# A change to a kernel

A Trainium2 kernel in Tile. Each change is traced through the code before it is run; then its result is given, and at the end why.

## The inputs

From the reference program:

~~~python
D_MODEL = 1024
BATCH = 1
SEQ = 512
DEPTH = 2
N_BRANCH = 4
BRANCH_WIDTH = 256
HEAD_DIM = 64
N_HEADS = BRANCH_WIDTH // HEAD_DIM
MLA_Q_RANK = 256
MLA_KV_RANK = 128
MLA_NOPE_DIM = 64
MLA_ROPE_DIM = 32
MLA_V_DIM = BRANCH_WIDTH // N_HEADS
ROPE_BASE = 10000.0
CONV_CH = BRANCH_WIDTH
CONV_WIDTH = 31
FORGET_BIAS_INIT = 3.0
Q_BLOCK = 128
N_GROUPS = 4
EXPERTS_PER_GROUP = 8
N_EXPERTS = N_GROUPS * EXPERTS_PER_GROUP
TOP_K = 2
EXPERT_FF = 256
ROW_BLOCK = 128
NORM_EPS = 1e-5
IN_SPLITS = (MLA_Q_RANK, MLA_KV_RANK, MLA_ROPE_DIM, 3 * BRANCH_WIDTH, 2 * CONV_CH, 3 * BRANCH_WIDTH, N_HEADS, N_BRANCH * D_MODEL)
N_IN = sum(IN_SPLITS)
kernel_name = 'hybrid_mla_stickbreak_conformer_fox_hiermoe'
~~~

The reference program's inputs, by name, type and shape:

~~~text
x: float32 [1, 512, 1024]
positions: int32 [1, 512]
w_in: float32 [2, 1024, 6564]
b_gate: float32 [2, 4096]
b_forget: float32 [2, 4]
mla_q_norm: float32 [2, 256]
mla_kv_norm: float32 [2, 128]
mla_w_uq: float32 [2, 256, 384]
mla_w_ukv: float32 [2, 128, 512]
conv_w: float32 [2, 31, 256]
conv_b: float32 [2, 256]
conv_ln_g: float32 [2, 256]
conv_ln_b: float32 [2, 256]
w_branch: float32 [2, 4, 256, 1024]
w_o: float32 [2, 1024, 1024]
ln1_g: float32 [2, 1024]
ln1_b: float32 [2, 1024]
w_router_group: float32 [2, 1024, 4]
b_router_group: float32 [2, 4]
w_router_expert: float32 [2, 1024, 32]
b_router_expert: float32 [2, 32]
w_exp_gate: float32 [2, 32, 1024, 256]
w_exp_up: float32 [2, 32, 1024, 256]
w_exp_down: float32 [2, 32, 256, 1024]
ln2_g: float32 [2, 1024]
ln2_b: float32 [2, 1024]
~~~

## The kernel

This version passes the check below. Parts that the changes do not touch are left out, as marked.

~~~python
from contextlib import ExitStack
import ml_dtypes
import numpy as np
import concourse.bass as bass
import concourse.tile as tile
from concourse import mybir
from concourse._compat import with_exitstack
F32 = mybir.dt.float32
F32R = mybir.dt.float32r
BF = mybir.dt.bfloat16
I32 = mybir.dt.int32
U32 = mybir.dt.uint32
AF = mybir.ActivationFunctionType
OP = mybir.AluOpType
# ... lines 15 to 18 left out
L = 2
S = 512
D = 1024
KD = D // 128
# ... lines 23 to 25 left out
NE = 32
SLOTS = 1024
CAP = 128
HALF = 64
LEAD, WIDE = 4, 4
UNITS = (NE - WIDE) // 2 + WIDE
OVER = 16
NO_ROW = 2048.0
BOUND = "offsets follow from counts of the router's choices, which add up to the number of slots"
C_ID, C_SUF, C_STRICT, C_STEP, C_PRE, C_MISC = 0, 128, 256, 384, 896, 928
# ... lines 36 to 46 left out
class Op:
    def __init__(self, f=None, h=None, l=None):
        self.f, self.h, self.l = f, h, l
# ... lines 50 to 52 left out
def consts_array():
# ... lines 54 to 75 left out
    key = np.where(e < LEAD, 2.0 ** 20 * (LEAD - e), 0) + NE - 1 - e
    c[:, C_KEY:C_KEY + NE] = key
    c[:NE, C_KEYC] = key
    c[:, C_WIN:C_WIN + 4] = CAP * np.arange(4)
    c[:, C_UNIT:C_UNIT + UNITS + OVER] = CAP * np.arange(UNITS + OVER)
# ... lines 81 to 89 left out
def mixer_moe_kernel(ctx: ExitStack, tc: tile.TileContext, a, out, dbg=None):
    nc = tc.nc
    PE, ACT, DVE, POOL, SP = nc.tensor, nc.scalar, nc.vector, nc.gpsimd, nc.sync
    consts = ctx.enter_context(tc.tile_pool(name="consts", bufs=1))
    small = ctx.enter_context(tc.tile_pool(name="small", bufs=2))
# ... lines 95 to 101 stand in the diff
    FILL, ROPE_AT = "kqag", 5
    ONACT, DVE_STATS = (), ((0,), (3,))
    HOT = POOL
    assert UNITS + OVER <= C_ROW - C_UNIT
    order = mybir.DependencyInfo(mybir.DependencyClass.NoSync, mybir.DependencyReason.DATA)
    table = dict(pre=None, users=[])
    def act(out_, in_, func, **kw):
        inst = ACT.activation(out_, in_, func, **kw)
        if func not in (AF.Copy, AF.Identity, AF.Abs, AF.Square):
            if table["pre"] is not None:
                tc.add_manual_dep(inst.ins, table["pre"].ins.name, order, reason="activation table")
            table["users"].append(inst)
# ... lines 114 to 123 left out
    def mm(o, x, y, start, stop):
        if x.h is not None and y.h is not None:
# ... lines 126 to 130 left out
    def group(o, pairs):
        for i, (x, y) in enumerate(pairs):
# ... lines 133 to 140 left out
        return ps.tile([128, 512], F32, name="ps_" + tag, tag=tag, bufs=bufs)
    def ps_mm():
        return pbank("mm", 3)
    def ps_s():
        return pbank("s", 2)
    def ps_t():
        return pbank("t", 1)
    def ps_p():
        return pbank("p", 1)
# ... lines 150 to 170 stand in the diff
            self.todo, self.have, self.issued, self.limit, self.queue = [], [], 0, 1 << 30, SP
        def add(self, src):
            self.todo.append(src)
        def buffer(self):
            return self.pl.tile([128, self.width], F32, name=self.tag, tag=self.tag, bufs=self.bufs)
        def fill(self):
            while self.todo and len(self.have) < self.bufs - 1 and self.issued < self.limit:
                self.issued += 1
                src = self.todo.pop(0)
                if callable(src):
                    src = src()
                n = src.shape[-1]
                r = self.buffer()
                self.queue.dma_start(r[:, :n], src)
                self.have.append(r[:, :n])
        def get(self):
            self.fill()
            r = self.have.pop(0)
            self.fill()
            return r
    def split_chunk(pl, src, width, bufs):
        n = src.shape[-1]
        h = pl.tile([128, width], F32R, name="wh", tag="wh", bufs=bufs)
        l = pl.tile([128, width], F32R, name="wl", tag="wl", bufs=bufs)
        split(h[:, :n], l[:, :n], src)
        return h[:, :n], l[:, :n]
    def split_group(pl, raw, c):
        nk = raw.shape[-1] // c // 2
        hs = []
        for q in range(2):
            h, l = split_chunk(pl, raw[:, q * nk * c:(q + 1) * nk * c], GC, HLB)
            hs.append((h.rearrange("p (k c) -> p k c", c=c), l.rearrange("p (k c) -> p k c", c=c)))
        return lambda k, c0, c1: Op(h=hs[k // nk][0][:, k % nk, c0:c1], l=hs[k // nk][1][:, k % nk, c0:c1])
    def weave(main, *fillers):
        done = [0] * len(fillers)
        for i, f in enumerate(main):
# ... lines 207 to 232 left out
    raws.limit = 1
# ... lines 234 to 243 left out
    raws.limit = 1 << 30
# ... lines 245 to 249 left out
    bfc = consts.tile([128, 5, 128], BF, name="bfc")
    SP.dma_start(bfc, a["consts_bf"])
    id_b, caus_b, diag_b, pre_b = (bfc[:, j] for j in range(4))
    suf_r = consts.tile([128, 128], F32R, name="suf_r")
    act(suf_r, neg_suf, AF.Copy)
    ones_b = consts.tile([128, 128], BF, name="ones_b")
# ... lines 256 to 261 left out
    x1_dram = dram.tile([S, D], F32, name="x1_dram")
# ... lines 263 to 265 left out
    def mixer(l, wpool_, wts, raws, xpool, xh, xl, par, ready):
        X = Op(h=xh, l=xl)
# ... lines 268 to 322 left out
        def pv(py, hh, kt, v, h, t, first, last):
            PE.matmul(py[hh * 64:hh * 64 + 64, kt * 128:], v_get(v, kt, h), t, start=first, stop=last,
                      skip_group_check=True)
# ... lines 326 to 348 left out
        class sticks:
            def __init__(self, v):
                self.v, self.items = v, [(h, kt) for h in range(4) for kt in (3, 2, 1, 0)]
                self.pz, self.e, self.hl, self.at, self.acc, self.py = {}, {}, {}, {}, {}, {}
# ... lines 353 to 531 left out
        def ev_sbk(c, p):
            sbl.append(ap.tile([128, S], F32R, name="sbl", tag="u", bufs=UB))
# ... lines 534 to 681 left out
        class projection:
            def __init__(self, evac, c=256, widths=(128, 128)):
                self.evac, self.c, self.widths, self.w = evac, c, widths, []
# ... lines 685 to 718 left out
        at = max(at_k + 6, 10)
# ... lines 720 to 722 left out
        at = max(at + 1, at_q + 6)
# ... lines 724 to 727 left out
        with tc.manual_schedule():
            use_table("natural_log_exp_and_others")
            table["pre"] = None
            for i in range(max(20, at)):
                z, u = divmod(i, 4)
                first, loads = [], mid[i]
# ... lines 734 to 783 left out
        R = routing(rp)
        xsrc = a["x"] if l == 0 else x_dram
        r = []
        for t in range(4):
            r.append(rp.tile([128, D], F32, name="r", bufs=4))
# ... lines 789 to 797 left out
        wf = rp.tile([128, KD, 36], F32, name="wf")
        ws = rp.tile([128, 2, 36], F32, name="ws")
        st, mv, pw, pc, pl, xt = {}, {}, {}, {}, {}, {}
        def evac(t, hf, p):
            rv = r[t][:, hf * 512:(hf + 1) * 512]
            DVE.scalar_tensor_tensor(rv, rv, ALPHA, p, op0=OP.mult, op1=OP.add)
            if hf == 0:
                st[t] = small.tile([128, 2, 6], F32, name="st", bufs=4)
# ... lines 806 to 811 left out
        def normalize(t):
            evac(t, 1, pw.pop(t))
            m = mv[t] = small.tile([128, 4], F32, name="mv", bufs=4)
            DVE.bn_aggr(m[:, 0:2], st[t])
# ... lines 816 to 818 left out
        def columns(t):
            pc[t] = [ps_y(), ps_mm()] if t % 2 else [ps_s(), ps_s()]
            for k in range(KD):
                PE.transpose(pc[t][k // 4][:, k % 4 * 128:k % 4 * 128 + 128], r[t][:, k * 128:(k + 1) * 128], ident)
        def scaled(t):
            xt[t] = rp.tile([128, KD, 128], F32, name="xt", bufs=2)
            for k in range(KD):
                pk, gk, bk = (pc[t][k // 4][:, k % 4 * 128:k % 4 * 128 + 128], par[:, P_L1G + k:P_L1G + k + 1],
                              par[:, P_L1B + k:P_L1B + k + 1])
                if t == 3 and k < 4:
                    DVE.tensor_scalar(xt[t][:, k], pk, gk, bk, op0=OP.mult, op1=OP.add)
                else:
                    act(xt[t][:, k], pk, AF.Identity, scale=gk, bias=bk)
        def router(t):
            pl[t] = ps_t()
            for k in range(KD):
                PE.matmul(pl[t][:, :36], xt[t][:, k], wr[:, k], start=k == 0, stop=k == KD - 1)
        def logits(t):
            DVE.tensor_tensor(R.lg[:, t, :36], pl[t][:, :36], br, op=OP.add)
        def affine(t, eng=POOL, queue=POOL):
            eng.tensor_tensor(r[t], r[t], lng, op=OP.mult)
            eng.tensor_tensor(r[t], r[t], lnb, op=OP.add)
            queue.dma_start(x1_dram[t * 128:(t + 1) * 128], r[t])
        def fold_norm():
            for q, at in ((1, P_L1B), (0, P_L1G)):
                DVE.tensor_tensor(wf, wr, bc(par[:, at:at + KD, None], [128, KD, 36]), op=OP.mult)
                DVE.tensor_reduce(ws[:, q], wf.rearrange("p k n -> p n k"), axis=AX.X, op=OP.add)
        def fold_sums():
            p = ps_p()
            PE.matmul(p[:, :72], ones_n, ws.rearrange("p q n -> p (q n)"), start=True, stop=True)
            DVE.tensor_copy(ws[:, 0], p[:, :36])
            DVE.tensor_tensor(ws[:, 1], br, p[:, 36:72], op=OP.subtract)
# ... lines 851 to 865 stand in the diff
            act(m[:, 2:3], m[:, 1:2], AF.Sqrt, bias=eps_t)
            DVE.reciprocal(m[:, 2:3], m[:, 2:3])
        def raw_logits(t):
            lg = R.lg[:, t, :36]
            DVE.scalar_tensor_tensor(lg, ws[:, 0], mv[t][:, 0:1], pl[t][:, :36], op0=OP.mult, op1=OP.add)
            DVE.scalar_tensor_tensor(lg, lg, mv[t][:, 2:3], ws[:, 1], op0=OP.mult, op1=OP.add)
        def raw_affine(t):
            m, lo, hi = mv[t], slice(0, 512), slice(512, 1024)
            DVE.scalar_tensor_tensor(m[:, 3:4], m[:, 0:1], -1.0, m[:, 2:3], op0=OP.mult, op1=OP.mult)
            DVE.scalar_tensor_tensor(r[t][:, lo], r[t][:, lo], m[:, 0:1], lng[:, lo], op0=OP.subtract, op1=OP.mult)
            DVE.scalar_tensor_tensor(r[t][:, lo], r[t][:, lo], m[:, 2:3], lnb[:, lo], op0=OP.mult, op1=OP.add)
# ... lines 877 to 883 stand in the diff
        for q in range(2):
            raw = raws.get()
            for c in range(2):
                wo.append(wo_chunk(wts, HLB, raw[:, c * 1024:(c + 1) * 1024]))
        for t in range(4):
            evac(t, 0, po[t])
        project(0, 0, KD)
        normalize(0)
        fold_norm()
        project(1, 0, KD)
# ... lines 894 to 901 left out
        project(2, 4, KD)
        router(0)
# ... lines 904 to 906 left out
        logits(0)
        R.choose(0)
        columns(2)
        affine(2)
        scaled(2)
# ... lines 912 to 931 stand in the diff
            for c in range(2):
                for j in range(2):
# ... lines 934 to 955 stand in the diff
    def bc(x, shape):
        return x.to_broadcast(shape)
    class routing:
        def __init__(self, rp):
            U = lambda name, shape, dt=F32: rp.tile([128] + list(shape), dt, name=name)
            T = lambda name, shape, dt=F32: small.tile([128] + list(shape), dt, name=name, bufs=1)
            self.lg = T("lg", [4, 40])
            DVE.memset(self.lg[:, :, 36:], NEG)
            self.g8, self.e8 = T("g8", [4, 8]), T("e8", [4, 8])
            self.gi, self.ei = U("gi", [4, 8], U32), U("ei", [4, 8], U32)
            self.gsel, self.ml = U("gsel", [4, 4]), U("ml", [2, NE])
# ... lines 967 to 972 stand in the diff
            for t in ts:
                DVE.max(self.g8[:, t], lg[:, t, 32:])
            for t in ts:
                DVE.max_index(self.gi[:, t], self.g8[:, t], lg[:, t, 32:])
            for t in ts:
                DVE.tensor_tensor(self.gsel[:, t], num4, bc(self.gi[:, t, 0:1], [128, 4]), op=OP.not_equal)
            for t in ts:
                DVE.scalar_tensor_tensor(self.ml[:, t % 2].rearrange("p (g j) -> p g j", j=8),
                                         bc(self.gsel[:, t, :, None], [128, 4, 8]), NEG,
                                         lg[:, t, :32].rearrange("p (g j) -> p g j", j=8), op0=OP.mult, op1=OP.add)
            for t in ts:
                DVE.max(self.e8[:, t], self.ml[:, t % 2])
            for t in ts:
                DVE.max_index(self.ei[:, t], self.e8[:, t], self.ml[:, t % 2])
            n, w = len(ts), slice(ts[0], ts[-1] + 1)
            for dst, op in ((self.oo, OP.is_equal), (self.lt, OP.is_gt)):
                DVE.tensor_tensor(dst[:, :, w], bc(num32[:, None, None], [128, 2, n, NE]),
                                  bc(self.ei[:, w, 0:2, None], [128, n, 2, NE]).rearrange("p t q e -> p q t e"), op=op)
            for q, src in enumerate((self.oo, self.lt)):
                DVE.tensor_tensor(self.ob[:, q, w], src[:, 0, w], src[:, 1, w], op=OP.add)
        def count(self, t):
            ob = self.ob[:, 0, t]
            if t == 0:
                self.pr = ps_p()
            prv = self.pr[:, :128].rearrange("p (t e) -> p t e", e=NE)
            PE.matmul(prv[:, t], pre_b, ob, start=t == 0, stop=False, skip_group_check=True)
# ... lines 999 to 1004 stand in the diff
            pc = self.pc = ps_y()[:, :128]
            for t in range(4):
                PE.matmul(pc[:32], self.ob[:, 0, t], ones_b, start=t == 0, stop=t == 3)
        def slots(self, rp, scratch):
            T = lambda name, shape, dt=F32: rp.tile([128] + list(shape), dt, name=name)
            num8 = cst[:, C_MISC + 4:C_MISC + 12]
            tokid = cst[:, C_MISC + 56:C_MISC + 64].rearrange("p (w t) -> p w t", t=4)
# ... lines 1012 to 1018 stand in the diff
            PE.matmul(pst[:, 32:64], cnb[:32], ident[:32, :32], start=True, stop=True)
            prod = scratch[:, :8 * NE].rearrange("p (q t e) -> p q t e", t=4, e=NE)
            DVE.tensor_tensor(prod, self.oo, bc(prv[:, None], [128, 2, 4, NE]), op=OP.mult)
            slot = T("slot", [2, 4])
            DVE.tensor_reduce(slot, prod, axis=AX.X, op=OP.add)
            hi = T("hi", [2, 4, 1])
            DVE.tensor_scalar(hi[:, :, :, 0], slot, 63.5, TO_128, op0=OP.subtract, op1=OP.add)
            low = T("low", [2, 4])
            DVE.scalar_tensor_tensor(low, hi[:, :, :, 0], TO_128, slot, op0=OP.subtract, op1=OP.subtract)
            hone = T("hone", [2, 4, 8])
            DVE.scalar_tensor_tensor(hone.rearrange("p q t h -> p (q t) h"),
                                     bc(hi.rearrange("p q t o -> p (q t) o"), [128, 8, 8]), TO_128,
                                     bc(num8[:, None, :], [128, 8, 8]), op0=OP.subtract, op1=OP.is_equal)
            hval = T("hval", [2, 4, 2, 8], BF)
# ... lines 1033 to 1039 stand in the diff
                    for w in range(2):
                        PE.matmul(pt_[:, :8], rone[:, q, t], hval[:, q, t, w], start=q + t + w == 0,
                                  stop=q + t + w == 5)
            toki = small.tile([128, 8], I32, name="toki")
            DVE.tensor_copy(toki, pt_[:, :8])
            self.pst = pst
            self.prs = self.ep.tile([128, 4, NE], F32, name="prs", bufs=1)
            ACT.copy(self.prs, prv)
            self.oos = self.ep.tile([128, 2, 4, NE], BF, name="oos", bufs=1)
            DVE.tensor_copy(self.oos, self.oo)
            return toki
        def plan(self):
            T = lambda name, n: self.kp.tile([128, n], F32, name=name, bufs=1)
            tb, c = self.tb, self.cnb[:NE, 0:1]
            off_r, cnt_r = tb[:NE, 0], tb[:NE, 1]
            io = cst[:NE, C_MISC + 16:C_MISC + 48]
            col = T("plan", 16)[:NE]
            rank, full, cap, base, off, exc, nwin, ovw, end, ecol = (col[:, j:j + 1] for j in range(10))
            vb = col[:, 10:11]
            rows = col[:, 11:14]
            m32 = T("m32", NE)[:NE]
            key = T("key", NE)[:NE]
            keyc = T("keyc", 1)[:NE]
# ... lines 1063 to 1065 left out
            DVE.tensor_reduce(rank, m32, axis=AX.X, op=OP.add)
            perm = T("perm", NE)[:NE]
            DVE.tensor_scalar(perm, io, rank, None, op0=OP.is_equal)
            DVE.tensor_tensor(m32, cnt_r, neg_suf[:NE, :NE], op=OP.mult)
            DVE.tensor_reduce(off, m32, axis=AX.X, op=OP.add)
            DVE.scalar_tensor_tensor(off, off, -1.0, c, op0=OP.mult, op1=OP.subtract)
            DVE.tensor_scalar(base, rank, float(LEAD), 0.0, op0=OP.subtract, op1=OP.max)
            DVE.tensor_scalar(full, base, float(WIDE), float(HALF), op0=OP.min, op1=OP.mult)
            DVE.scalar_tensor_tensor(base, rank, float(HALF), full, op0=OP.mult, op1=OP.add)
            DVE.tensor_scalar(cap, rank, float(LEAD), float(HALF), op0=OP.is_ge, op1=OP.mult)
            DVE.tensor_scalar(full, rank, float(LEAD + WIDE), None, op0=OP.is_lt)
            DVE.tensor_tensor(cap, cap, full, op=OP.mult)
            DVE.tensor_scalar(cap, cap, float(HALF), None, op0=OP.add)
            DVE.tensor_tensor(exc, c, cap, op=OP.subtract)
            w4 = T("w4", 4)[:NE]
            DVE.tensor_scalar(w4, cst[:NE, C_WIN:C_WIN + 4], exc, None, op0=OP.is_lt)
            DVE.tensor_reduce(nwin, w4, axis=AX.X, op=OP.add)
            DVE.tensor_copy(ecol, cst[:NE, C_MISC + 56:C_MISC + 57])
            p = ps_t()
            PE.matmul(p[:NE, 128:129], cst[:NE, C_PRE:C_PRE + NE], nwin, start=True, stop=True)
            PE.matmul(p[0:1, 0:NE], ecol, perm, start=True, stop=True)
# ... lines 1087 to 1092 stand in the diff
            DVE.tensor_scalar(s2, io[:, :OVER], end, None, op0=OP.is_lt)
            DVE.tensor_tensor(sel, sel, s2, op=OP.mult)
            DVE.tensor_tensor(rows[:, 1:2], off, cap, op=OP.add)
            DVE.scalar_tensor_tensor(vb, ovw, -float(CAP), rows[:, 1:2], op0=OP.mult, op1=OP.add)
            DVE.tensor_tensor(rows[:, 0:1], base, off, op=OP.subtract)
            DVE.tensor_tensor(rows[:, 2:3], cap, base, op=OP.add)
            DVE.scalar_tensor_tensor(rows[:, 2:3], ovw, float(CAP), rows[:, 2:3], op0=OP.mult, op1=OP.subtract)
            DVE.tensor_scalar(rows[:, 2:3], rows[:, 2:3], float(UNITS * CAP), None, op0=OP.add)
            dg = self.kp.tile([128, 3, NE], F32, name="dg", bufs=1)[:NE]
            for k in range(3):
                DVE.tensor_scalar(dg[:, k], ident[:NE, :NE], rows[:, k:k + 1], -1.0, op0=OP.mult, op1=OP.mult)
            p = ps_t()
            PE.matmul(p[0:1, 0:OVER], ecol, sel, start=True, stop=True)
# ... lines 1106 to 1121 stand in the diff
            DVE.tensor_tensor(o, o, row(2), op=OP.mult)
            DVE.tensor_tensor(q, self.prs, row(0), op=OP.add)
            DVE.tensor_tensor(o, o, q, op=OP.add)
            prod = T("rowp", [2, 4, NE])
            DVE.tensor_tensor(prod, self.oos, bc(o[:, None], [128, 2, 4, NE]), op=OP.mult)
            row8 = T("row8", [2, 4])
            DVE.tensor_reduce(row8, prod, axis=AX.X, op=OP.add)
            n = UNITS + OVER
            hi, low = T("rhi", [8, 1]), T("rlow", [8])
            r8 = row8.rearrange("p q t -> p (q t)")
            DVE.tensor_scalar(hi[:, :, 0], r8, 63.5, TO_128, op0=OP.subtract, op1=OP.add)
            DVE.scalar_tensor_tensor(low, hi[:, :, 0], TO_128, r8, op0=OP.subtract, op1=OP.subtract)
            hone = T("rhone", [8, n], BF)
            DVE.scalar_tensor_tensor(hone, bc(hi, [128, 8, n]), TO_128,
                                     bc(cst[:, None, C_UNIT:C_UNIT + n], [128, 8, n]), op0=OP.subtract, op1=OP.is_equal)
            hv = T("rhv", [2, 8, n], BF)
            DVE.tensor_tensor(hv[:, 0], hone, bc(cst[:, C_ROW:C_ROW + 8, None], [128, 8, n]), op=OP.mult)
            DVE.tensor_scalar(hv[:, 1], hone, cst[:, C_ROW + 8:C_ROW + 9], None, op0=OP.mult)
            one = T("rone2", [8, 128], BF)
            p = ps_t()
            for j in range(8):
                DVE.tensor_scalar(one[:, j], bfc[:, 4], low[:, j:j + 1], 0.0, op0=OP.add, op1=OP.is_equal)
                for w in range(2):
                    PE.matmul(p[:, :n], one[:, j], hv[:, w, j], start=j + w == 0, stop=j + w == 8)
            rowi = self.kp.tile([128, n], I32, name="rowi")
            DVE.tensor_scalar(rowi, p[:, :n], -1.0, NO_ROW, op0=OP.mult, op1=OP.add)
            self.rowi = rowi
        def weigh(self):
            tb = self.tb = self.kp.tile([128, 2, NE], F32, name="tb", bufs=1)
            DVE.tensor_copy(tb, self.pst[:, :64].rearrange("p (q e) -> p q e", e=NE))
            self.ge = self.kp.tile([128, 4, 4], F32, name="ge", bufs=1)
            self.d2 = self.kp.tile([128, 4, 1], F32, name="d2", bufs=1)
            DVE.tensor_tensor(self.ge, self.lg[:, :, 32:36], bc(self.g8[:, :, 0:1], [128, 4, 4]), op=OP.subtract)
            DVE.tensor_tensor(self.d2, self.e8[:, :, 1:2], self.e8[:, :, 0:1], op=OP.subtract)
        def weigh_exp(self):
            ACT.preload_act_table_set("exp_and_others")
            table.update(pre=None, users=[])
            act(self.ge, self.ge, AF.Exp)
            act(self.d2, self.d2, AF.Exp)
            ACT.preload_act_table_set("silu_and_others")
            table.update(users=[])
    def moe(l, R, toki, manual, epool, ring, est, gs):
        regs = R.regs
# ... lines 1165 to 1171 stand in the diff
        st = {}
        nxt = []
        w1 = small.tile([128, 4, 1], F32, name="w1")
        w2 = small.tile([128, 4, 1], F32, name="w2")
# ... lines 1176 to 1178 left out
        def at(j, engines):
            return val(j, engines, NE - 1)
        units = [(r, r + 1) for r in range(0, LEAD, 2)]
        pairs = [(r, r + 1) for r in range(LEAD + WIDE, NE, 2)]
        for i in range(WIDE):
            units += [(LEAD + i,)] + pairs[i * len(pairs) // WIDE:(i + 1) * len(pairs) // WIDE]
        wide = lambda u: len(units[u]) == 1
        row0 = lambda r: r * HALF + HALF * min(max(r - LEAD, 0), WIDE)
        def expert(r, what, c):
            if r < LEAD:
                return a[what][l, r, :, c * 2048:(c + 1) * 2048]
            def f():
                e = val(slice(r, r + 1), (ENG.SP,), NE - 1)
                return a[what][l][bass.ds(e, 1), :, c * 2048:(c + 1) * 2048].rearrange("o p c -> p (o c)")
            return f
        for i, u in enumerate(units):
            if i >= LEAD // 2:
# ... lines 1196 to 1213 stand in the diff
                off = val(slice(NE + r, NE + r + 1), (eng,), SLOTS)
                op(xw[:, :, j * HALF:(j + 1) * HALF], xs[:, :, bass.ds(off + plus if plus else off, HALF)])
            st[u] = dict(X=xw)
        def gemm(u, c):
            s_ = st[u]
            if c == 0:
                s_["p"] = ps_mm()
                s_["w"] = []
            if c % 2 == 0:
                s_["w"] = [est.get().rearrange("p (k n) -> p k n", n=512) for r in units[u]]
            for k in (2 * c, 2 * c + 1):
                for h, w in zip(halves(u), s_["w"]):
                    PE.matmul(s_["p"][h], s_["X"][:, k, h], w[:, k % 4], start=k == 0, stop=k == KD - 1,
                              skip_group_check=True)
        def hidden(key):
            s_ = st[key]
            p = s_["p"]
            sg = xb.tile([128, 256], F32, name="sg", tag="sg", bufs=2)
            act(sg, p[:, :256], AF.Silu)
            DVE.tensor_tensor(sg, sg, p[:, 256:512], op=OP.mult)
            s_["sg"] = sg
        def hidden_t(key):
            s_ = st[key]
            pt = ps_t()
            for c in range(2):
                PE.transpose(pt[:, c * 128:(c + 1) * 128], s_["sg"][:, c * 128:(c + 1) * 128], ident)
            ht = xb.tile([128, 2, 128], F32, name="ht", tag="ht", bufs=2)
            act(ht, pt[:, :256].rearrange("p (c n) -> p c n", n=128), AF.Copy)
            s_["ht"] = ht
        def evict(ob, hf, p):
            if hf:
                DVE.tensor_copy(ob[:, 512:], p)
            else:
                table["last"] = ACT.activation(ob[:, :512], p, AF.Copy)
        def scatter(ob, idx):
            POOL.indirect_dma_start(out=ys_dram[:, :], out_offset=bass.IndirectOffsetOnAxis(ap=idx, axis=0),
                                    in_=ob, in_offset=None, bounds_check=SLOTS - 1, oob_is_err=False)
        def down(u):
            s_ = st.pop(u)
            ws = [est.get().rearrange("p (c n) -> p c n", n=D) for r in units[u]]
            ob = xb.tile([128, D], F32, name="ob", tag="ob", bufs=2)
            for hf in range(2):
                p = ps_s()
                for c in range(2):
                    for h, w in zip(halves(u), ws):
                        PE.matmul(p[h], s_["ht"][:, c, h], w[:, c, hf * 512:(hf + 1) * 512], start=c == 0, stop=c == 1,
                                  skip_group_check=True)
                evict(ob, hf, p)
            i = row0(units[u][0]) // CAP
            scatter(ob, R.rowi[:, i:i + 1])
        def weigh():
            gsum = small.tile([128, 4, 1], F32, name="gsum", bufs=1)
            DVE.tensor_reduce(gsum[:, :, 0], R.ge, axis=AX.X, op=OP.add)
            DVE.tensor_scalar(w1, R.d2, 1.0, None, op0=OP.add)
            DVE.tensor_tensor(w1, w1, gsum, op=OP.mult)
            DVE.reciprocal(w1, w1)
            DVE.tensor_tensor(w2, R.d2, w1, op=OP.mult)
        x1, ln = [], []
        def last_loads(name):
            if name == "nxt" and l + 1 == L:
                return
            dst = ring.last([128, 2, D], name)
            if name == "x1":
                t = len(x1)
                x1.append(dst)
                SP.dma_start(dst, x1_dram[t * 256:(t + 1) * 256].rearrange("(t p) d -> p t d", p=128))
            elif name == "ln":
                ln.append(dst)
                SP.dma_start(dst[:, 0], a["ln2_g"][l:l + 1].to_broadcast([128, D]))
                SP.dma_start(dst[:, 1], a["ln2_b"][l:l + 1].to_broadcast([128, D]))
            else:
                dst = dst.rearrange("p a d -> p (a d)")
                SP.dma_start(dst, mixer_weights(l + 1)[len(nxt)])
                nxt.append(dst)
        gs += [xb.tile([128, D], F32, name="g", tag="ob", bufs=2) for j in range(2)] + gs[:2]
        def gather(j):
# ... lines 1290 to 1303 stand in the diff
                    PE.transpose(p[:, k * 128:(k + 1) * 128], gs[j][:, (hf * 4 + k) * 128:(hf * 4 + k + 1) * 128],
# ... lines 1305 to 1324 stand in the diff
                if u + 1 < UNITS:
                    gemm(u + 1, c)
                if c == 1:
                    hidden_t(u)
            if u + 1 < UNITS:
                hidden(u + 1)
            down(u)
            for name in (LOADS_END if l + 1 == L else LOADS).get(UNITS - u, ()):
# ... lines 1333 to 1336 left out
        nv = nc.values_load(regs[0:1, 2 * NE + 2 * OVER:2 * NE + 2 * OVER + 1], min_val=0, max_val=OVER,
                            skip_runtime_bounds_check_because=BOUND)
        with tc.For_i(0, nv, 1) as j:
            v = val(bass.ds(j + 2 * NE + OVER, 1), (ENG.DVE,), SLOTS)
            ev = val(bass.ds(j + 2 * NE, 1), (ENG.SP,), NE - 1)
            xw = xa.tile([128, KD, CAP], F32, name="xw", tag="xw", bufs=2)
            DVE.tensor_copy(xw, xs[:, :, bass.ds(v, CAP)])
            oi = xb.tile([128, 1], I32, name="oi")
            DVE.tensor_copy(oi, R.rowi[:, bass.ds(j + UNITS, 1)])
            p = ps_mm()
            for c in range(4):
                w = xa.tile([128, 2, 512], F32, name="ow", tag="xw", bufs=2)
                SP.dma_start(w.rearrange("p k n -> p (k n)"),
                             a["w_gu"][l][bass.ds(ev, 1), :, c * 1024:(c + 1) * 1024].rearrange("o p c -> p (o c)"))
                for k in range(2):
                    PE.matmul(p, xw[:, 2 * c + k], w[:, k], start=c + k == 0, stop=c + k == 4)
            st["o"] = dict(p=p)
            hidden("o")
            hidden_t("o")
            ht = st.pop("o")["ht"]
            po = [ps_s(), ps_s()]
            for c in range(2):
                w = xa.tile([128, D], F32, name="ow", tag="xw", bufs=2)
                SP.dma_start(w, a["w_dn"][l][bass.ds(ev, 1), :, c * D:(c + 1) * D].rearrange("o p c -> p (o c)"))
                for hf in range(2):
                    PE.matmul(po[hf], ht[:, c], w[:, hf * 512:(hf + 1) * 512], start=c == 0, stop=c == 1)
            ob = xb.tile([128, D], F32, name="ob", tag="ob", bufs=2)
# ... lines 1364 to 1369 left out
    def combine(l, dst, w1, w2, xp, ln, nxt, ring, epool):
# ... lines 1371 to 1375 left out
        def add(t, q):
            DVE.scalar_tensor_tensor(x2[t], yt[t][:, q], (w1, w2)[q][:, t], x2[t], op0=OP.mult, op1=OP.add)
        def stats(t):
# ... lines 1379 to 1385 left out
            st = small.tile([128, 2, 6], F32, name="st", bufs=4)
# ... lines 1387 to 1419 left out
        with tc.manual_schedule():
# ... lines 1421 to 1427 left out
            if not last:
# ... lines 1429 to 1434 left out
                X = Op(h=dst[1], l=dst[2])
# ... lines 1436 to 1479 left out
def layout(inp):
# ... lines 1481 to 1510 left out
    kp = lambda v: v.reshape(L, NE, KD, 128, 256).transpose(0, 1, 3, 2, 4)
# ... lines 1512 to 1545 left out
~~~

## The check

Each version is built for the chip and then run in the instruction-level simulator with its race detector on. The run must end, and the outputs must be finite and agree with the reference within bounds. A version can fail by a data race, a semaphore race, a deadlock, NaN or inf, wrong values, a read of memory that it has not written, or a refusal by the build. The simulator fills memory that was never written with NaN and refuses most reads of bytes that still belong to an earlier tile. Tile gives a tile its slot at its first write; tiles of one tag take their slots in the order in which the code first writes them, while other ready work may be reordered; a deadlock over slots is found when the kernel is built.

## Change 1, to the kernel above

~~~diff
--- before.py
+++ after.py
@@ -95,7 +95,7 @@
     ps = ctx.enter_context(tc.tile_pool(name="ps", bufs=2, space=PSUM))
     dram = ctx.enter_context(tc.tile_pool(name="dram", bufs=1, space=DRAM))
     MR, HLB, UB = 2, 4, 28
-    ER, ER2 = 11, 4
+    ER, ER2 = 9, 4
     N_T0 = 42
     LOADS = {4: ("x1",), 3: ("x1", "nxt"), 2: ("nxt", "ln")}
     LOADS_END = {4: ("x1",), 3: ("x1",), 2: ("ln",)}
@@ -150,21 +150,18 @@
     def ps_y():
         return pbank("y", 1)
     class Ring:
-        def __init__(self, first, n):
-            self.parts, self.at = [(first, n)], 0
-        def more(self, pl, n):
-            assert self.at <= self.parts[0][1]
-            self.parts.append((pl, n))
+        def __init__(self):
+            self.cycle, self.at, self.bufs = [], 0, {}
+        def more(self, pl, tag, n):
+            self.cycle += [(pl, tag)] * n
+            self.bufs[tag] = n
         def last(self, shape, name):
-            pl, n = self.parts[0]
-            return pl.tile(shape, F32, name=name, tag="er0", bufs=n)
+            return self.one(self.cycle[0], shape, name)
+        def one(self, part, shape, name):
+            return part[0].tile(shape, F32, name=name, tag=part[1], bufs=self.bufs[part[1]])
         def tile(self, shape, name):
-            at = self.at % sum(n for _, n in self.parts)
-            self.at += 1
-            for i, (pl, n) in enumerate(self.parts):
-                if at < n:
-                    return pl.tile(shape, F32, name=name, tag="er%d" % i, bufs=n)
-                at -= n
+            self.at = self.at % len(self.cycle) + 1
+            return self.one(self.cycle[self.at - 1], shape, name)
     class Stream:
         def __init__(self, pl, tag, bufs, width):
             self.pl, self.tag, self.bufs, self.width = pl, tag, bufs, width
@@ -851,15 +848,16 @@
         def raw_columns(t, hf):
             if hf == 0:
                 xt[t] = rp.tile([128, KD, 128], F32, name="xt", bufs=2)
-            p = ps_mm() if hf else ps_y()
+                pc[t] = [ps_y(), ps_mm()]
+            p = pc[t][hf]
             for k in range(4):
                 PE.transpose(p[:, k * 128:k * 128 + 128], r[t][:, (hf * 4 + k) * 128:(hf * 4 + k + 1) * 128], ident)
             act(xt[t][:, hf * 4:hf * 4 + 4], p.rearrange("p (k c) -> p k c", c=128), AF.Copy)
         def raw_router(t, hf):
             if hf == 0:
-                pl[t] = ps_s()
+                pl[t] = pl[t - 1][:, 64:]
             for k in range(hf * 4, hf * 4 + 4):
-                PE.matmul(pl[t][:, :36], xt[t][:, k], wf[:, k], start=k == 0, stop=k == KD - 1)
+                PE.matmul(pl[t][:, :36], xt[t][:, k], wf[:, k], start=k == 0, stop=k == KD - 1, skip_group_check=True)
         def raw_stats(t):
             m = mv[t] = small.tile([128, 4], F32, name="mv", bufs=4)
             DVE.bn_aggr(m[:, 0:2], st[t])
@@ -877,7 +875,18 @@
             act(r[t][:, hi], r[t][:, hi], AF.Identity, scale=m[:, 2:3], bias=m[:, 3:4])
             POOL.tensor_tensor(r[t][:, hi], r[t][:, hi], lng[:, hi], op=OP.mult)
             POOL.tensor_tensor(r[t][:, hi], r[t][:, hi], lnb[:, hi], op=OP.add)
-            SP.dma_start(x1_dram[t * 128:(t + 1) * 128], r[t])
+            POOL.dma_start(x1_dram[t * 128:(t + 1) * 128], r[t])
+        def lead(t):
+            m = small.tile([128, LEAD, 1], F32, name="lm", bufs=2)
+            DVE.scalar_tensor_tensor(m[:, :, 0], R.rank(t), 1.0, R.ob[:, 0, t, :LEAD], op0=OP.add, op1=OP.mult)
+            one = R.ep.tile([128, LEAD, HALF], F32, name="lone", bufs=2)
+            DVE.tensor_tensor(one, bc(bfc[:, 4, None, 1:HALF + 1], [128, LEAD, HALF]), bc(m, [128, LEAD, HALF]),
+                              op=OP.is_equal)
+            if t == 0:
+                R.lead.extend((ps_s(), ps_s(), ps_mm(), ps_mm()))
+            for k in range(KD):
+                PE.matmul(R.lead[k // 2][:, k % 2 * 256:k % 2 * 256 + 256], r[t][:, k * 128:(k + 1) * 128],
+                          one.rearrange("p e j -> p (e j)"), start=t + k % 2 == 0, stop=t == 3, skip_group_check=True)
         manual = tc.manual_schedule()
         manual.__enter__()
         wo = []
@@ -912,20 +921,19 @@
         router(1)
         raw_columns(3, 0)
         project(3, 4, KD)
-        logits(1)
-        R.choose(1)
+        router(2)
         R.count(0)
-        R.count(1)
         for p in (fpool, ypool, mpool):
             close(p)
         epool, ep = pool("est", "right")
         R.ep = ep
-        ring = Ring(ep, ER)
-        est = Stream(ep, "er", ER + ER2 - 1, 2048)
+        ring = Ring()
+        ring.more(ep, "er0", ER)
+        est = Stream(ep, "er", ER + ER2 + 1, 2048)
         est.buffer = lambda: ring.tile([128, 2048], "er")
         gs = []
         for n in range(2):
-            g = ring.tile([128, 2, D], "g")
+            g = ep.tile([128, 2, D], F32, name="g", tag="er2", bufs=2)
             DVE.memset(g[:, 0, :1], 0.0)
             gs += [g[:, 0], g[:, 1]]
         for e in range(0, LEAD, 2):
@@ -934,22 +942,31 @@
                     est.add(a["w_gu"][l, e + j, :, c * 2048:(c + 1) * 2048])
         for j in range(2):
             est.add(a["w_dn"][l, j])
+        for j in range(2, 4):
+            est.add(a["w_dn"][l, j])
         est.queue = SP
-        est.limit = ER - 2
+        est.limit = ER
         est.fill()
         evac(3, 1, pw.pop(3))
         raw_stats(3)
-        router(2)
+        raw_router(3, 0)
         raw_columns(3, 1)
-        raw_router(3, 0)
         raw_router(3, 1)
+        logits(1)
+        logits(2)
+        R.choose(1, 2)
+        R.count(1)
+        R.count(2)
+        lead(0)
+        raw_logits(3)
+        R.choose(3)
         raw_affine(3)
-        logits(2)
-        raw_logits(3)
-        R.choose(2, 3)
-        R.count(2)
         R.count(3)
+        R.totals()
+        lead(1)
+        lead(2)
         toki = R.slots(rp, lng)
+        lead(3)
         for p in (rpool, wpool_):
             close(p)
         return R, toki, manual, epool, ring, est, gs
@@ -967,6 +984,9 @@
             self.oo, self.lt, self.ob = U("oo", [2, 4, NE], BF), U("lt", [2, 4, NE], BF), U("ob", [2, 4, NE], BF)
             self.regs = T("regs", [100], I32)[:1]
             DVE.memset(self.regs, 0)
+            self.lead = []
+        def rank(self, t):
+            return self.pr[:, 128 + t * LEAD:128 + (t + 1) * LEAD]
         def choose(self, *ts):
             num4, num32 = cst[:, C_MISC + 12:C_MISC + 16], cst[:, C_MISC + 16:C_MISC + 48]
             lg = self.lg
@@ -999,6 +1019,9 @@
             if t < 3:
                 PE.matmul(prv[:, t + 1:], ones_b, bc(ob[:, None], [128, 3 - t, NE]), start=False, stop=False,
                           skip_group_check=True)
+                PE.matmul(self.pr[:, 128 + (t + 1) * LEAD:128 + 4 * LEAD].rearrange("p (t e) -> p t e", e=LEAD), ones_b,
+                          bc(ob[:, None, :LEAD], [128, 3 - t, LEAD]), start=False, stop=False, skip_group_check=True)
+            PE.matmul(self.rank(t), pre_b, ob[:, :LEAD], start=False, stop=False, skip_group_check=True)
             PE.matmul(prv, ones_b, bc(self.ob[:, 1, t, None], [128, 4, NE]), start=False, stop=t == 3,
                       skip_group_check=True)
         def totals(self):
@@ -1012,7 +1035,6 @@
             io = bfc[:, 4]
             prv = self.pr[:, :128].rearrange("p (t e) -> p t e", e=NE)
             cnb = self.cnb = small.tile([128, 128], F32, name="cnb", bufs=1)
-            self.totals()
             ACT.copy(cnb[:32], self.pc[:32])
             pst = ps_t()
             PE.matmul(pst[:, 0:32], cnb[:32], cst[:32, C_PRE:C_PRE + 32], start=True, stop=True)
@@ -1033,7 +1055,7 @@
             for w in range(2):
                 HOT.tensor_tensor(hval[:, :, :, w], hone, bc(tokid[:, w, None, :, None], [128, 2, 4, 8]), op=OP.mult)
             rone = T("rone", [2, 4, 128], BF)
-            pt_ = ps_mm()
+            pt_ = ps_y()
             for q in range(2):
                 for t in range(4):
                     DVE.tensor_scalar(rone[:, q, t], io, low[:, q, t:t + 1], 0.0, op0=OP.add, op1=OP.is_equal)
@@ -1087,6 +1109,10 @@
             PE.matmul(p[0:1, NE:2 * NE], off, perm, start=True, stop=True)
             DVE.tensor_copy(self.regs[:, 0:2 * NE], p[0:1, 0:2 * NE])
             DVE.tensor_copy(ovw, p[:NE, 128:129])
+            self.parts = io, ecol, nwin, ovw, end, off, cap, base, vb, rows
+        def left_over(self):
+            io, ecol, nwin, ovw, end, off, cap, base, vb, rows = self.parts
+            T = lambda name, n: self.kp.tile([128, n], F32, name=name, bufs=1)
             DVE.tensor_tensor(end, ovw, nwin, op=OP.add)
             sel, s2 = T("sel", OVER)[:NE], T("sel2", OVER)[:NE]
             DVE.tensor_scalar(sel, io[:, :OVER], ovw, None, op0=OP.is_ge)
@@ -1106,16 +1132,15 @@
             PE.matmul(p[0:1, OVER:2 * OVER], vb, sel, start=True, stop=True)
             PE.matmul(p[0:1, 2 * OVER:2 * OVER + 1], nwin, one_c[:NE], start=True, stop=True)
             PE.matmul(p[:, 128:128 + 3 * NE], ones_n[:NE], dg.rearrange("p k e -> p (k e)"), start=True, stop=True)
-            self.ovp = p
-        def rows(self):
-            p = self.ovp
-            T = lambda name, shape, dt=F32: self.kp.tile([128] + list(shape), dt, name=name, bufs=1)
-            bt = T("bt", [3, NE])
-            ov = T("ov", [2 * OVER + 1])[:1]
+            bt = self.bt = self.kp.tile([128, 3, NE], F32, name="bt", bufs=1)
+            ov = self.kp.tile([128, 2 * OVER + 1], F32, name="ov", bufs=1)[:1]
             DVE.tensor_copy(bt, p[:, 128:128 + 3 * NE].rearrange("p (k e) -> p k e", e=NE))
             DVE.tensor_copy(ov, p[0:1, 0:2 * OVER + 1])
             DVE.tensor_tensor(ov[:, OVER:2 * OVER], ov[:, OVER:2 * OVER], cst[:1, C_UNIT:C_UNIT + OVER], op=OP.add)
             DVE.tensor_copy(self.regs[:, 2 * NE:2 * NE + 2 * OVER + 1], ov)
+        def rows(self):
+            T = lambda name, shape, dt=F32: self.kp.tile([128] + list(shape), dt, name=name, bufs=1)
+            bt = self.bt
             o, q = T("rowo", [4, NE]), T("rowq", [4, NE])
             row = lambda k: bc(bt[:, k:k + 1], [128, 4, NE])
             DVE.tensor_tensor(o, self.prs, row(1), op=OP.is_ge)
@@ -1165,7 +1190,7 @@
         spool, sp_ = pool("spool", "right")
         xs = sp_.tile([128, KD, SLOTS + CAP], F32, name="xs")
         ering, er2 = pool("est2")
-        ring.more(er2, ER2)
+        ring.more(er2, "er1", ER2)
         apool, xa = pool("xa")
         bpool, xb = pool("xb")
         R.kp = xb
@@ -1196,18 +1221,20 @@
                 for c in range(2):
                     for r in u:
                         est.add(expert(r, "w_gu", c))
-                for r in units[i - 1]:
+                for r in units[i - 1] if i > LEAD // 2 else ():
                     est.add(expert(r, "w_dn", 0))
         for r in units[-1]:
             est.add(expert(r, "w_dn", 0))
         def halves(u):
             return [slice(0, CAP)] if wide(u) else [slice(0, HALF), slice(HALF, CAP)]
-        def window(u, at0=None):
+        def lead_window(u):
             xw = xa.tile([128, KD, CAP], F32, name="xw", tag="xw", bufs=2)
-            if at0 is not None:
-                DVE.tensor_copy(xw[:, :, at0[1]], xs[:, :, at0[0]])
-                st[u] = dict(X=xw)
-                return
+            for b, p in enumerate(R.lead):
+                (DVE.tensor_copy if b % 2 else ACT.copy)(xw[:, 2 * b:2 * b + 2], p.rearrange("p (k n) -> p k n", k=2)[
+                    :, :, u * CAP:(u + 1) * CAP])
+            st[u] = dict(X=xw)
+        def window(u):
+            xw = xa.tile([128, KD, CAP], F32, name="xw", tag="xw", bufs=2)
             for j in range(2):
                 eng, op = ((ENG.DVE, DVE.tensor_copy), (ENG.Activation, ACT.copy))[j]
                 r, plus = (units[u][0], j * HALF) if wide(u) else (units[u][j], 0)
@@ -1290,14 +1317,7 @@
             POOL.indirect_dma_start(out=gs[j], out_offset=None, in_=x1_dram[:, :],
                                     in_offset=bass.IndirectOffsetOnAxis(ap=toki[:, j:j + 1], axis=0),
                                     bounds_check=S - 1, oob_is_err=False)
-        est.limit = LEAD * 2 + 2
-        est.fill()
-        for j in range(6):
-            gather(j)
-        R.weigh()
-        R.plan()
-        R.weigh_exp()
-        for j in range(8):
+        def turned(j):
             for hf in range(2):
                 p = (ps_p() if hf else ps_y()) if j % 2 else ps_s()
                 for k in range(4):
@@ -1305,20 +1325,53 @@
                                  ident)
                 (ACT.copy if hf or j in ONACT else DVE.tensor_copy)(xs[:, hf * 4:hf * 4 + 4, j * 128:(j + 1) * 128],
                                                                     p.rearrange("p (k c) -> p k c", c=128))
-            if j < 2:
-                gather(j + 6)
-            if j == 1:
-                POOL.memset(xs[:, :, SLOTS:], 0.0)
-                est.limit = 1 << 30
-                est.fill()
-        window(0)
-        window(1)
+        est.limit = LEAD * 3
+        est.fill()
+        est.bufs = ER + ER2 - 1
+        for j in range(6):
+            gather(j)
+        POOL.memset(xs[:, :, SLOTS:], 0.0)
+        lead_window(0)
+        lead_window(1)
+        R.weigh()
+        gemm(0, 0)
+        gemm(0, 1)
+        R.plan()
+        R.weigh_exp()
+        est.limit = 1 << 30
+        est.fill()
+        gemm(0, 2)
+        gemm(0, 3)
+        R.left_over()
+        hidden(0)
+        gemm(1, 0)
+        gemm(1, 1)
+        hidden_t(0)
         R.rows()
+        turned(0)
+        gather(6)
+        turned(1)
+        gather(7)
+        gemm(1, 2)
+        gemm(1, 3)
+        hidden(1)
+        turned(2)
+        down(0)
+        turned(3)
+        hidden_t(1)
+        turned(4)
+        down(1)
+        for j in range(5, 8):
+            turned(j)
+        ring.more(R.ep, "er2", 2)
+        est.bufs += 2
+        window(2)
+        window(3)
         weigh()
         for c in range(4):
-            gemm(0, c)
-        hidden(0)
-        for u in range(UNITS):
+            gemm(2, c)
+        hidden(2)
+        for u in range(2, UNITS):
             if u + 2 < UNITS:
                 window(u + 2)
             for c in range(4):
~~~

### Trace

1. Hunks in order.
   - ER goes from 11 to 9.
   - `Ring` becomes a cycle of (pool, tag) pairs.
   - `raw_columns` takes `[ps_y(), ps_mm()]`; `raw_router` puts `pl[3]` in columns 64 and up of `pl[2]`'s bank.
   - `raw_affine` stores from POOL.
   - The new `lead(t)` writes two "s" and two "mm" banks.
   - The mixer tail is reordered: `router(2)` comes before `logits(1)`, the g tiles get tag "er2", and the limits change.
   - `routing` gains `rank`, with `pr` columns 128 to 143.
   - `totals` moves, and `pt_` becomes `ps_y()`.
   - `plan` is split into `plan` and `left_over`, and `rows` loses its head.
   - `ring.more` takes a tag; `w_dn` for experts 0 to 3 is queued early.
   - `lead_window` replaces the fixed windows.
   - The moe prologue now mixes `turned(j)`, `gemm`, `hidden` and `down` for units 0 and 1; the main loop starts at u = 2.

2. Ring: does space or order break? "er0" has 9 buffers and "er2" has 2, both in `ep` and 8 KiB each, so 11 as before. The cycle is 9 er0, then 4 er1, and 2 er2 join later through `ring.more(R.ep, "er2", 2)`. `bufs[tag]` exists before each use, because `more` sets it. The g tiles name "er2" with `bufs=2` directly, which agrees. `Stream.fill` holds at most `bufs - 1`: 9 + 4 + 1 - 1 = 13, limited to `ER` = 9 before er1 exists. Nine loads fill nine er0 buffers. The 12 lead loads are 8 `w_gu` and 4 `w_dn`, equal to `LEAD * 3`. This fits.

3. `pl[3]` inside `pl[2]`'s bank: does `start=k == 0` of `raw_router(3, 0)` spoil `pl[2]`? `router(2)` has issued all 8 matmuls by then. The Trainium skill's PSUM page states that the first matmul's flag clears bits and not data over the bank, so columns 0 to 35 keep their sums for `logits(2)`. Column 64 starts its own group with clear bits. The values hold.

4. `router(2)` before `logits(1)`: tag "t" has one bank, so `pl[2]`'s first write waits for `logits(1)` on DVE. DVE reaches `logits(1)` after the memsets, `evac(3, 1, ...)` and `raw_stats(3)`. Those need `project(3, 4, KD)`, which precedes `router(2)` on PE, and a Sqrt on ACT fed by DVE. None needs PE work after `router(2)`, so the wait ends.

5. `rank`: who starts columns 128 to 143? `count(0)` begins with `start=t == 0`, which clears the bank's bits. The first matmul on each rank column then overwrites and later ones add. `rank(0)` holds tile 0's strict prefix; `rank(t)` adds the earlier tiles through `ones_b`. `lead(t)` reads after `count(t)`. One PSUM input goes to that DVE instruction, which is legal.

6. `lead`: the stationary operand is `r[t][:, k*128:...]`, the moving one is [128, 256], and the output is half a bank. `start=t + k % 2 == 0` fires only for t = 0 with even k; at odd k the bits are clear, so the first write overwrites. k = 0..7 maps to banks 0..3 in halves. `lead_window(u)` reads columns `u*128` to `u*128 + 127` of both halves, which are experts 2u and 2u + 1, 64 each. `m` is rank + 1 for chosen tokens and 0 otherwise, against 1..64. The indices agree. The four banks are released by `lead_window(1)`; `gemm(0, 0)` uses the third "mm" bank. No "s" bank is requested between.

7. The split `plan`: `left_over` takes `io, ecol, nwin, ...` through `self.parts`, and `regs` columns 0 to 63 are written in `plan`, before `est.limit = 1 << 30` loads expert numbers. `bt` is written in `left_over` before `rows` reads it. Each name has its writer first.

8. The prologue: which slots do `down(0)` and `turned(4)` hold? `gs += [xb.tile([128, D], F32, name="g", tag="ob", bufs=2) for j in range(2)] + gs[:2]` makes `gs[4]` and `gs[5]` the two slots of tag "ob"; `gs[0..3]` are er2 halves and `gs[6..7]` repeat `gs[0..1]`. `gather(4)` and `gather(5)`, in `for j in range(6)`, write both. Their last readers are the transposes of `turned(4)` and `turned(5)`, through `gs[j][:, (hf * 4 + k) * 128:...]`.

9. `down(0)` also makes `ob = xb.tile([128, D], F32, name="ob", tag="ob", bufs=2)`, the third tile of that tag. Its first write is in `evict(ob, hf, p)`. That write needs a slot, so it waits for `turned(4)` or `turned(5)`. In the code the order is `turned(2)`, `down(0)`, `turned(3)`, `hidden_t(1)`, `turned(4)`, `down(1)`, then `turned(5)` to `turned(7)`. Both readers come after `down(0)`. Can they still run first?

10. Banks of tag "s", two of them, by `pbank("s", 2)`:
   - `turned(2)`: j even, so `ps_s()` for hf 0 and 1; both are copied to `xs` and released.
   - `down(0)`: `p = ps_s()` for hf 0 and 1; both are held until `evict` has read them.
   - `turned(3)`: j odd, `ps_y` and `ps_p`; independent.
   - `turned(4)`: j even, `ps_s()` again; it needs the bank of `down(0)` hf 0.
   - `turned(5)`: j odd, `ps_y` and `ps_p`.

   The chain is: `evict` of `down(0)` waits for an "ob" slot; the older slot needs `turned(4)`'s transposes; these need an "s" bank; that bank needs `evict` of `down(0)`. That is a closed loop.

11. Could `gs[5]` open it? Its release needs `turned(5)`, on "y" and "p". `turned(5)` stands after `turned(4)` and `down(1)` on the PE stream, and `down(1)` itself takes two "s" banks after `turned(4)`'s. If PE keeps code order, it stands at `turned(4)`. Only a scheduler that lifts `turned(5)` over both, and gives the third "ob" tile slot 1, would escape. Lines that say whether this section is under `manual` are partly left out, but `manual` is entered in the mixer and handed to `moe`, and no printed line of the prologue leaves it. Tag order also rules out giving `turned(4)`'s bank ahead of `down(0)`'s.

12. Did the earlier order have this loop? There, all eight j iterations preceded `window(0)` and any `down`, so both "ob" slots were free at the first `evict`. The moved `down(0)` is what creates it.

13. Forecast: the ring, rank, lead banks and split plan close on the printed lines. The cycle of step 10 involves tags "ob" and "s", each with exactly two buffers, and does not depend on timing once PE keeps its order. The build should report a deadlock over slots before any simulation. A pass would require reordering `turned(5)` ahead of `down(1)`.

Verdict before the run: it deadlocks (chance of passing: 7 in 100).

### Result

The version deadlocked.

~~~text
DeadlockException: Deadlock detected!
Tile regs_9041 (needed by I-9042, InstMemset from kernel.py::986) is waiting for a slot of tag 'regs' (without tag= or offset=, a tile's tag is its name) of pool 'small' (bufs=1); all of that tag's slots are held by regs_3473.
Tile ob_4276 (needed by I-4282, InstActivation from kernel.py::1274) is waiting for a slot of tag 'ob' (without tag= or offset=, a tile's tag is its name) of pool 'xb' (bufs=2); all of that tag's slots are held by g_3992, g_3993.
Tile ps_s_4309 (needed by I-4310, InstMatmult from kernel.py::1324) is waiting for a slot of tag 's' of pool 'ps' (bufs=2); all of that tag's slots are held by ps_s_4277, ps_s_4283.
Tile er_4411 (needed by I-4412, InstDMACopy from kernel.py::181) is waiting for a slot of tag 'er1' of pool 'est2' (bufs=4); all of that tag's slots are held by er_3996, er_3998, er_4082, er_4329.
If the tiles on a line above must be live at the same time, raise bufs= for their tag or give some of them another tag.
  line 1595, in kernel: with tile.TileContext(nc) as tc:
~~~

## Trying a fix

Step 10 found it: ob_4276 is the "ob" tile of `down(0)`, kept out by g_3992 and g_3993 (`gs[4]`, `gs[5]`); ps_s_4309 is the bank of `turned(4)`, kept out by ps_s_4277 and ps_s_4283. Both readers must precede `down(0)`; er_4411 and regs_9041 wait downstream.

~~~diff
--- before.py
+++ after.py
@@ -1357,10 +1357,11 @@
         hidden(1)
         turned(2)
-        down(0)
         turned(3)
         hidden_t(1)
         turned(4)
+        turned(5)
+        down(0)
         down(1)
-        for j in range(5, 8):
+        for j in range(6, 8):
             turned(j)
         ring.more(R.ep, "er2", 2)
~~~

`turned(4)` and `turned(5)` now free both "ob" slots before the first `evict`, and no undrained `down` holds an "s" bank then. The order of `est.get()` is unchanged, `down(0)` before `down(1)`, and both `ht` tiles fit in two buffers. No tile or space is added. The risk is a fault in the new lead banks, the shared router bank or the grown ring that the deadlock kept from running. Chance of passing: 83 in 100.

The patched version passed the check.

The pass confirms that the reordered prologue breaks the cycle; no chip ran it. The patch cures the fault but adds more order than needed. "Both readers must precede `down(0)`" is too strong: `down(0)` needs one slot, which `turned(4)` frees, so `turned(5)` need not precede it. Placing `turned(5)` before `down(0)`, and `turned(3)` and `hidden_t(1)` too, gives up some interleaving. The patch changes neither the buffer counts of `er_4411` and `regs_9041` nor the order of `est.get()`, so its pass bears out that both waits were downstream.

## Why change 1 failed

The rule comes from the slot statement under "The check" and from the message: a tile gets its slot at its first write, and a slot stays held until the earlier tile's readers are done. The wait of a new tile for a borrowed slot is no fault by itself: `evict` of `down(0)` first writes its "ob" tile on ACT, while the readers in `turned(4)` are on PE. It became a deadlock because `turned(4)` needs an "s" bank, and `down(0)` holds both until its `evict` has read them.

Before the change, the whole loop over eight j ran ahead of any `down`, so the borrowed slots were free by then.

On a chip. The build stops while the instructions are being ordered, so no program exists and nothing reaches a chip.

The trace in hindsight. Steps 8 to 10 decided it, and they hold: two tags with two buffers each, and `turned(4)` between them.

Recounted: 9 + 2 ring buffers against 11 before, 8 + 4 lead loads equal to `LEAD * 3`, and rank columns 128 to 143.

Step 11 rested on left-out lines, saying that "Lines that say whether this section is under `manual` are partly left out"; the build's refusal settles that no reordering escaped. The doubts that steps 2 to 7 closed concern lines which the patched version keeps, and it passed the check.

To carry over. When a prologue interleaves work that borrows a tag's slots for other tiles, find each borrowed tile's last reader, and check that nothing this reader needs, be it a PSUM bank or earlier work on its own engine, waits for the first write of the next tile that needs that slot.
